# A change to a kernel

A Trainium2 kernel in Tile. Each change is traced through the code before it is run; then its result is given, and at the end why.

## The reference

~~~python
import math
import jax, jax.numpy as jnp
from jax import lax
import numpy as np
D_MODEL = 1024
BATCH = 1
SEQ = 2048
DEPTH = 1
CHUNK = 64
Q_BLOCK = 128
SB_HEADS = 16
SB_HEAD_DIM = 64
SB_WIDTH = SB_HEADS * SB_HEAD_DIM
CV_WIDTH = D_MODEL
CV_KERNEL = 31
LN_EPS = 1e-5
DEEPNORM_ALPHA = (2.0 * DEPTH) ** 0.25
DEEPNORM_BETA = (8.0 * DEPTH) ** -0.25
SPLIT_SIZES = (SB_WIDTH, SB_WIDTH, SB_WIDTH, SB_WIDTH, CV_WIDTH, CV_WIDTH, CV_WIDTH, D_MODEL, D_MODEL)
IN_WIDTH = sum(SPLIT_SIZES)
SPLIT_POINTS = tuple(int(i) for i in np.cumsum(SPLIT_SIZES)[:-1])
kernel_name = "stickbreak_conformer_gated_hybrid"
def _layer_norm(x, g, b):
    xf = x.astype(jnp.float32)
    mu = jnp.mean(xf, axis=-1, keepdims=True)
    var = jnp.mean(jnp.square(xf - mu), axis=-1, keepdims=True)
    y = (xf - mu) * lax.rsqrt(var + LN_EPS) * g.astype(jnp.float32) + b.astype(jnp.float32)
    return y.astype(x.dtype)
def _stick_breaking_attention(q, k, v):
    seq = q.shape[1]
    scale = 1.0 / math.sqrt(q.shape[-1])
    qf = q.astype(jnp.float32) * scale
    kf = k.astype(jnp.float32)
    vf = v.astype(jnp.float32)
    outs = []
    for start in range(0, seq, Q_BLOCK):
        end = start + Q_BLOCK
        logits = jnp.einsum('bqhd,bkhd->bhqk', qf[:, start:end], kf[:, :end])
        t_idx = start + jnp.arange(Q_BLOCK)[:, None]
        s_idx = jnp.arange(end)[None, :]
        mask = s_idx < t_idx
        log_not_beta = jnp.where(mask, jax.nn.log_sigmoid(-logits), 0.0)
        later = lax.cumsum(log_not_beta, axis=3, reverse=True) - log_not_beta
        weights = jnp.where(mask, jnp.exp(jax.nn.log_sigmoid(logits) + later), 0.0)
        outs.append(jnp.einsum('bhqk,bkhd->bqhd', weights, vf[:, :end]))
    return jnp.concatenate(outs, axis=1).astype(q.dtype)
def _causal_depthwise_conv(u, w, b):
    kw = w.shape[0]
    y = lax.conv_general_dilated(
        u, w[:, None, :].astype(u.dtype), window_strides=(1,), padding=[(kw - 1, 0)],
        dimension_numbers=('NWC', 'WIO', 'NWC'), feature_group_count=u.shape[-1])
    return y + b.astype(u.dtype)
def _hybrid_layer(x, w_in, w_sb_proj, conv_w, conv_b, conv_ln_g, conv_ln_b,
                  w_cv_proj, w_out, ln_g, ln_b):
    bsz, seq, _ = x.shape
    h = x @ w_in
    q, k, v, z_sb, c_val, c_gate, z_cv, g_sb, g_cv = jnp.split(h, SPLIT_POINTS, axis=-1)
    to_heads = lambda t: t.reshape(bsz, seq, SB_HEADS, SB_HEAD_DIM)
    o_sb = _stick_breaking_attention(to_heads(q), to_heads(k), to_heads(v)).reshape(bsz, seq, SB_WIDTH)
    y_sb = (o_sb * jax.nn.silu(z_sb)) @ w_sb_proj
    u = c_val * jax.nn.sigmoid(c_gate)
    u = _causal_depthwise_conv(u, conv_w, conv_b)
    u = jax.nn.silu(_layer_norm(u, conv_ln_g, conv_ln_b))
    y_cv = (u * jax.nn.silu(z_cv)) @ w_cv_proj
    merged = jax.nn.sigmoid(g_sb) * y_sb + jax.nn.sigmoid(g_cv) * y_cv
    return _layer_norm(DEEPNORM_ALPHA * x + merged @ w_out, ln_g, ln_b)
def setup_inputs(seed: int = 0) -> dict:
    key = jax.random.key(seed)
    ks = jax.random.split(key, 14)
    n = lambda kk, shape: jax.random.normal(kk, shape, dtype=jnp.float32)
    x = n(ks[0], (BATCH, SEQ, D_MODEL))
    ln_in_g = 1.0 + 0.02 * n(ks[1], (D_MODEL,))
    ln_in_b = 0.02 * n(ks[2], (D_MODEL,))
    w_in = n(ks[3], (DEPTH, D_MODEL, IN_WIDTH)) * D_MODEL ** -0.5
    w_sb_proj = n(ks[4], (DEPTH, SB_WIDTH, D_MODEL)) * (SB_WIDTH ** -0.5) * DEEPNORM_BETA
    conv_w = n(ks[5], (DEPTH, CV_KERNEL, CV_WIDTH)) * CV_KERNEL ** -0.5
    conv_b = 0.02 * n(ks[6], (DEPTH, CV_WIDTH))
    conv_ln_g = 1.0 + 0.02 * n(ks[7], (DEPTH, CV_WIDTH))
    conv_ln_b = 0.02 * n(ks[8], (DEPTH, CV_WIDTH))
    w_cv_proj = n(ks[9], (DEPTH, CV_WIDTH, D_MODEL)) * (CV_WIDTH ** -0.5) * DEEPNORM_BETA
    w_out = n(ks[10], (DEPTH, D_MODEL, D_MODEL)) * (D_MODEL ** -0.5) * DEEPNORM_BETA
    ln_post_g = 1.0 + 0.02 * n(ks[11], (DEPTH, D_MODEL))
    ln_post_b = 0.02 * n(ks[12], (DEPTH, D_MODEL))
    return {"x": x, "ln_in_g": ln_in_g, "ln_in_b": ln_in_b, "w_in": w_in,
            "w_sb_proj": w_sb_proj, "conv_w": conv_w, "conv_b": conv_b,
            "conv_ln_g": conv_ln_g, "conv_ln_b": conv_ln_b, "w_cv_proj": w_cv_proj,
            "w_out": w_out, "ln_post_g": ln_post_g, "ln_post_b": ln_post_b}
def reference(x, ln_in_g, ln_in_b, w_in, w_sb_proj, conv_w, conv_b, conv_ln_g, conv_ln_b,
              w_cv_proj, w_out, ln_post_g, ln_post_b):
    h = _layer_norm(x, ln_in_g, ln_in_b)
    for l in range(DEPTH):
        h = _hybrid_layer(h, w_in[l], w_sb_proj[l], conv_w[l], conv_b[l], conv_ln_g[l],
                          conv_ln_b[l], w_cv_proj[l], w_out[l], ln_post_g[l], ln_post_b[l])
    return h
_first_inputs = setup_inputs
def setup_inputs(seed=0):
    import zlib
    import numpy as np
    out = dict(_first_inputs(seed))
    spreads = {}
    factors = {'ln_in_b': 2.759,
     'conv_b': 8.0,
     'conv_ln_g': 8.0,
     'conv_ln_b': 8.0,
     'ln_post_g': 2.829,
     'ln_post_b': 2.887}
    for name, (base, spread) in spreads.items():
        noise = np.random.default_rng([zlib.crc32(name.encode()), seed]).standard_normal(out[name].shape)
        drawn = base * np.exp(spread * noise) if base else spread * noise
        out[name] = __import__('jax').numpy.asarray(drawn.astype(out[name].dtype))
    for name, factor in factors.items():
        out[name] = (out[name] * factor).astype(out[name].dtype)
    return out
_narrow_inputs = setup_inputs
def setup_inputs(seed=0):
    out = dict(_narrow_inputs(seed))
    wider = {'conv_ln_g': 6.74, 'conv_ln_b': 7.01, 'ln_post_g': 3.18, 'ln_post_b': 3.18}
    for name, times in wider.items():
        mean = out[name].mean()
        out[name] = (mean + times * (out[name] - mean)).astype(out[name].dtype)
    return out
_drawn_inputs = setup_inputs
def setup_inputs(seed=0):
    import zlib
    import numpy as np
    out = dict(_drawn_inputs(seed))
    spreads = {}
    factors = {}
    for name, (base, spread) in spreads.items():
        noise = np.random.default_rng([zlib.crc32(name.encode()), seed]).standard_normal(out[name].shape)
        drawn = base * np.exp(spread * noise) if base else spread * noise
        out[name] = __import__('jax').numpy.asarray(drawn.astype(out[name].dtype))
    for name, factor in factors.items():
        out[name] = (out[name] * factor).astype(out[name].dtype)
    return out
~~~

## The kernel

This version passes the check below.

~~~python
from contextlib import ExitStack
import concourse.bass as bass
import concourse.tile as tile
from concourse import mybir
from concourse.masks import make_identity
from concourse._compat import with_exitstack
F32 = mybir.dt.float32
F32R = mybir.dt.float32r
AF = mybir.ActivationFunctionType
ALU = mybir.AluOpType
P = 128
S = 2048
D = 1024
KB = D // P
CH = 512
NCH = S // CH
HALF = 1024
NPAIR = 8
KW = 31
EPS = 1e-5
ALPHA = 2.0 ** 0.25
QS = 0.125
LOW = 10_000_000
NBW = 4
LEAD = 5.0
QW = 256
COL_Q, COL_K, COL_V, COL_Z, COL_CV, COL_CG, COL_ZC, COL_GS, COL_GC = [i * D for i in range(9)]
@with_exitstack
def layer_kernel(ctx: ExitStack, tc, x, w_in, w_sb, w_cv, w_out, vecs, cw, rows, out):
    nc = tc.nc
    PS = bass.MemoryType.PSUM
    ctx.enter_context(tc.manual_schedule(engines={mybir.EngineType.PE}))
    const = ctx.enter_context(tc.tile_pool(name="const", bufs=1))
    ident = const.tile([P, P], F32, name="ident")
    make_identity(nc, ident)
    ones = const.tile([P, P], F32, name="ones")
    nc.gpsimd.memset(ones, 1.0 / D)
    vec = const.tile([P, 5, KB], F32, name="vec")
    nc.sync.dma_start(out=vec, in_=vecs)
    g_in, b_in, c_b, c_g, c_lb = (vec[:, i, :] for i in range(5))
    cwt = const.tile([P, KB, KW], F32, name="cwt")
    nc.sync.dma_start(out=cwt, in_=cw)
    csum = const.tile([P, KB, (KW + 1) // 2], F32, name="csum")
    nc.vector.tensor_copy(out=csum, in_=cwt[:, :, KW - 1::-2])
    nc.vector.tensor_tensor(out=csum[:, :, :KW // 2], in0=csum[:, :, :KW // 2], in1=cwt[:, :, KW - 2::-2], op=ALU.add)
    mhalf = const.tile([P, 1], F32, name="mhalf")
    nc.gpsimd.memset(mhalf, -0.5)
    mrs = const.tile([P, S // P, 2], F32, name="mrs")
    def dram(shape, dt, name):
        return tc.dram_tile(shape, dt, name=name)
    def dma(dst, src):
        nc.sync.dma_start(out=dst.bitcast(F32) if dst.dtype == F32R else dst,
                          in_=src.bitcast(F32) if src.dtype == F32R else src)
    CM = [(c, m) for c in range(NCH) for m in range(KB)]
    asb = {(c, m): dram([P, CH], F32, f"asb{c}_{m}") for c, m in CM}
    acv = {(c, m): dram([P, CH], F32, f"acv{c}_{m}") for c, m in CM}
    mdr = {(c, m): dram([P, CH], F32, f"mdr{c}_{m}") for c, m in CM}
    pdr = {(c, m): dram([P, CH], F32, f"pdr{c}_{m}") for c, m in CM}
    qdr = {(c, m): dram([2, P, CH], F32R, f"qdr{c}_{m}") for c, m in CM}
    kdr = {(c, m): dram([2, P, CH], F32R, f"kdr{c}_{m}") for c, m in CM}
    vdr = {(c, m, a): dram([P, 4, P], F32R, f"vdr{c}_{m}_{a}") for c, m in CM for a in (0, 1)}
    gat = {(c, m, e): dram([P, CH], F32, f"gat{c}_{m}{e}") for c, m in CM for e in ("s", "c", "z", "b", "u")}
    xdr = {(c, e): dram([P, KB, CH], F32R, f"xdr{c}_{e}") for c in (2, 3) for e in (0, 1)}
    ydr = {(h, m): dram([P, 2, HALF // 2], F32, f"ydr{h}_{m}") for h in (0, 1) for m in range(KB)}
    ydq = {(h, m): dram([P, 2, HALF // 2], F32, f"ydq{h}_{m}") for h in (0, 1) for m in range(KB)}
    def split(src, hi, lo):
        nc.scalar.activation(hi, src, AF.Copy)
        nc.vector.tensor_tensor(out=lo, in0=src, in1=hi.bitcast(F32), op=ALU.subtract)
    def rsqrt_eps(dst, var, n):
        nc.gpsimd.tensor_scalar(out=dst, in0=var, scalar1=EPS, scalar2=None, op0=ALU.add)
        nc.gpsimd.tensor_tensor(out=dst, in0=dst, in1=mhalf.to_broadcast([P, n]), op=ALU.pow)
    xa = ctx.enter_context(tc.tile_pool(name="xa", bufs=2))
    wp = ctx.enter_context(tc.tile_pool(name="wp", bufs=2))
    sg_p = ctx.enter_context(tc.tile_pool(name="sg", bufs=2))
    cv_p = ctx.enter_context(tc.tile_pool(name="cv", bufs=1))
    sm = ctx.enter_context(tc.tile_pool(name="sm", bufs=4))
    mm_p = ctx.enter_context(tc.tile_pool(name="mmp", bufs=2, space=PS))
    tp_p = ctx.enter_context(tc.tile_pool(name="tpp", bufs=2, space=PS))
    def st(dt=F32):
        return sg_p.tile([P, CH], dt, name="st", tag="st", bufs=6)
    def tpt():
        return tp_p.tile([P, CH], F32, name="tp")
    def load_w(src, col):
        hi = wp.tile([P, KB, P], F32R, name="whi", bufs=2)
        lo = wp.tile([P, KB, P], F32R, name="wlo", bufs=2)
        for g in range(2):
            ks = slice(g * 4, g * 4 + 4)
            raw = wp.tile([P, 4, P], F32, name="wraw", bufs=2)
            nc.sync.dma_start(out=raw, in_=src.rearrange("(kb p) n -> p kb n", p=P)[:, ks, col:col + P])
            split(raw, hi[:, ks], lo[:, ks])
        return hi, lo
    class Fill:
        def __init__(self):
            self.pieces = []
            self.blocks = []
            self.later = []
        def add(self, cost, fn):
            self.pieces.append((cost, fn))
            for e in self.later:
                e[0] -= 1
            due = [e[1] for e in self.later if e[0] <= 0]
            self.later = [e for e in self.later if e[0] > 0]
            self.pieces += due
        def delay(self, n, cost, fn):
            self.later.append([n, (cost, fn)])
        def parts(self, src, col, xs, use):
            b = {"src": (src, col)}
            me = len(self.blocks)
            self.blocks.append(b)
            def weights(n):
                if n < len(self.blocks) and "w" not in self.blocks[n]:
                    self.blocks[n]["w"] = load_w(*self.blocks[n]["src"])
            def chunk(c, acts):
                box = {}
                def piece(g):
                    if g == 0:
                        weights(me)
                        box["ps"] = mm_p.tile([P, CH], F32, name="mm")
                    if g == 2:
                        weights(me + 1)
                    wh, wl = b["w"]
                    xh, xl = acts()
                    for kb in (2 * g, 2 * g + 1):
                        for n, (l, r) in enumerate(((wh, xh), (wh, xl), (wl, xh))):
                            nc.tensor.matmul(box["ps"], lhsT=l[:, kb], rhs=r[:, kb], start=(kb == 0 and n == 0),
                                             stop=(kb == KB - 1 and n == 2))
                    if g == 3:
                        with tc.high_priority(offset=500):
                            use(c, box["ps"])
                return [(1.3, lambda g=g: piece(g)) for g in range(4)]
            return [chunk(c, acts) for c, acts in xs]
        def extend(self, pieces):
            for p_ in pieces:
                self.add(*p_)
        def block(self, src, col, xs, use, after=None):
            for (c, _), p_ in zip(xs, self.parts(src, col, xs, use)):
                self.extend(p_)
                if after:
                    after(self, c)
        def pair(self, one, two, between=()):
            (a0, a1), (b0, b1) = self.parts(*one), self.parts(*two)
            for k, p_ in enumerate(between):
                self.delay(1 + k, *p_)
            self.extend(a0 + b0)
            assert not between or not self.later
            self.extend(b1 + a1)
    xt = {}
    def half(h):
        return (2 * h + 1, 2 * h)
    def xs(h):
        return [(c, lambda c=c: xt[c]) for c in half(h)]
    def prep(c):
        rows_ = []
        def load():
            for j in range(4):
                rb = c * 4 + j
                bs = sm.tile([P, 2, 6], F32, name="bs")
                xr = [kv.tile([P, CH], F32, name="xr", tag="k2" if j < 2 else "v2", bufs=8) for _ in range(2)]
                for q in range(2):
                    nc.sync.dma_start(out=xr[q], in_=x[rb * P:(rb + 1) * P, q * CH:(q + 1) * CH])
                    nc.vector.bn_stats(out=bs[:, q], in_=xr[q])
                nc.vector.bn_aggr(out=mrs[:, rb], in_=bs)
                rsqrt_eps(mrs[:, rb, 1:2], mrs[:, rb, 1:2], 1)
                for q in range(2):
                    nc.vector.tensor_scalar(out=xr[q], in0=xr[q], scalar1=mrs[:, rb, 0:1], scalar2=mrs[:, rb, 1:2],
                                            op0=ALU.subtract, op1=ALU.mult)
                rows_.append(xr)
        def turn(kb):
            if kb == 0:
                xt[c] = (xa.tile([P, KB, CH], F32R, name="xh"), xa.tile([P, KB, CH], F32R, name="xl"))
            xh, xl = xt[c]
            tp = tpt()
            for j in range(4):
                nc.tensor.transpose(out=tp[:, j * P:(j + 1) * P],
                                    in_=rows_[j][kb // 4][:, kb % 4 * P:(kb % 4 + 1) * P], identity=ident)
            f = st()
            nc.scalar.activation(f, tp, AF.Identity, scale=g_in[:, kb:kb + 1], bias=b_in[:, kb:kb + 1])
            split(f, xh[:, kb], xl[:, kb])
            if c >= 2 and kb == KB - 1:
                dma(xdr[c, 0], xh)
                dma(xdr[c, 1], xl)
        return load, [(0.44, lambda kb=kb: turn(kb)) for kb in range(KB)]
    def reprep(c):
        xt[c] = (xa.tile([P, KB, CH], F32R, name="xh"), xa.tile([P, KB, CH], F32R, name="xl"))
        for e in range(2):
            dma(xt[c][e], xdr[c, e])
    def use_qk(dr, i):
        def use(c, ps):
            hi, lo = st(F32R), st(F32R)
            split(ps, hi, lo)
            dma(dr[c, i][0], hi)
            dma(dr[c, i][1], lo)
        return use
    def block_v(F, i, h):
        vs = {}
        def use(c, ps):
            vs[c] = st()
            nc.scalar.activation(vs[c], ps, AF.Copy)
        def turn(c):
            tp = tpt()
            for j in range(4):
                nc.tensor.transpose(out=tp[:, j * P:(j + 1) * P], in_=vs[c][:, j * P:(j + 1) * P], identity=ident)
            for a in range(2):
                t = st(F32R)
                tv = t.rearrange("p (b e d) -> p b e d", b=4, e=2)
                split(tp.rearrange("p (b e d) -> p b e d", b=4, e=2)[:, :, a], tv[:, :, a], tv[:, :, 1 - a])
                dma(vdr[c, i, a], tv.rearrange("p b e d -> p b (e d)"))
        F.block(w_in, COL_V + i * P, xs(h), use, after=lambda F, c: F.delay(3, 0.44, lambda: turn(c)))
    def silu_to(i, e):
        def use(c, ps):
            s = st()
            nc.scalar.activation(s, ps, AF.Sigmoid)
            nc.vector.tensor_tensor(out=s, in0=ps, in1=s, op=ALU.mult)
            dma(gat[c, i, e], s)
        return use
    def sig_to(i, e):
        def use(c, ps):
            s = st()
            nc.scalar.activation(s, ps, AF.Sigmoid)
            dma(gat[c, i, e], s)
        return use
    def even_odd(t):
        return t.rearrange("p (e n) -> p n e", e=2)
    def block_u(F, m, h):
        sg = {}
        def use_g(c, ps):
            sg[c] = sg_p.tile([P, CH], F32, name="gt", bufs=2)
            nc.scalar.activation(sg[c], ps, AF.Sigmoid)
        def use_v(c, ps):
            u = st()
            nc.vector.tensor_tensor(out=even_odd(u), in0=ps, in1=sg[c], op=ALU.mult)
            dma(gat[c, m, "u"], u)
            if c == 2 * h:
                slow.extend(conv(m, h))
        F.block(w_in, COL_CG + m * P, xs(h), use_g)
        F.block(w_in, COL_CV + m * P, xs(h), use_v)
    H0, H1 = (KW + 1) // 2, KW // 2
    HN = HALF // 2
    def conv(m, h):
        n = HN + H1
        def load():
            u = cv_p.tile([P, 2, HN + H0], F32, name="cu")
            for q in range(2):
                dma(u[:, :, q * 256:(q + 1) * 256], gat[2 * h + q, m, "u"].rearrange("p (e n) -> p e n", e=2))
            if h == 1:
                nc.gpsimd.memset(u[:, :, HN:HN + H1], 0.0)
            else:
                dma(u[:, :, HN:HN + H1], gat[2, m, "u"].rearrange("p (e n) -> p e n", e=2)[:, :, :H1])
            return u
        def run():
            u = load()
            for _ in range(4):
                yield
            d0 = cv_p.tile([P, n], F32, name="cd")
            y = cv_p.tile([P, 2, HN], F32, name="cy")
            u0, u1, y0, y1 = u[:, 0], u[:, 1], y[:, 0], y[:, 1]
            nc.vector.tensor_scalar(out=y1, in0=u1[:, :HN], scalar1=csum[:, m, 0:1], scalar2=c_b[:, m:m + 1],
                                    op0=ALU.mult, op1=ALU.add)
            yield
            def tap(dst, src, j, t, first):
                nc.vector.scalar_tensor_tensor(out=dst, in0=src[:, j:j + HN], scalar=t, in1=first, op0=ALU.mult, op1=ALU.add)
            for j in range(1, H0):
                tap(y1, u1, j, csum[:, m, j:j + 1], y1)
                yield
            nc.vector.tensor_tensor(out=d0, in0=u0[:, :n], in1=u1[:, :n], op=ALU.subtract)
            yield
            nc.vector.tensor_tensor(out=u1[:, :n - 1], in0=u0[:, 1:n], in1=u1[:, :n - 1], op=ALU.subtract)
            yield
            for j in range(H0):
                tap(y0, d0, j, cwt[:, m, KW - 1 - 2 * j:KW - 2 * j], y0 if j else y1)
                yield
            for j in range(H1):
                tap(y1, u1, j, cwt[:, m, KW - 2 - 2 * j:KW - 1 - 2 * j], y1)
                yield
            dma(ydr[h, m], y)
        return [run()]
    def conv_ln(c):
        nb = CH // P
        sums = []
        box = {}
        hs = slice(c % 2 * 256, c % 2 * 256 + 256)
        h = c // 2
        def add_sums(n, src):
            if len(sums) == n:
                sums.append(sg_p.tile([P, CH], F32, name="sum", bufs=1))
                nc.vector.tensor_copy(out=sums[n], in_=src)
            else:
                nc.vector.tensor_tensor(out=sums[n], in0=src, in1=sums[n], op=ALU.add)
        def copied(ps):
            dst = sg_p.tile([P, CH], F32, name="mu", bufs=1)
            nc.scalar.activation(dst, ps, AF.Copy)
            return dst
        def s1(m):
            y = st()
            dma(y.rearrange("p (e n) -> p e n", e=2), ydr[h, m][:, :, hs])
            add_sums(0, y)
        def s2(m):
            y = st()
            dma(y.rearrange("p (e n) -> p e n", e=2), ydr[h, m][:, :, hs])
            nc.vector.tensor_tensor(out=y, in0=y, in1=box["mu"], op=ALU.subtract)
            dma(ydq[h, m][:, :, hs], y.rearrange("p (e n) -> p e n", e=2))
            nc.scalar.activation(y, y, AF.Square)
            add_sums(1, y)
        def m1():
            ps = tpt()
            nc.tensor.matmul(ps, lhsT=ones, rhs=sums[0], start=True, stop=True)
            box["mu"] = copied(ps)
        def m2():
            ps = tpt()
            for b in range(nb):
                nc.tensor.matmul(ps[:, b:b + 1], lhsT=sums[1][:, b * P:(b + 1) * P], rhs=ones[:, 0:1], start=True, stop=True)
            v = sm.tile([P, nb], F32, name="var", bufs=2)
            nc.vector.tensor_copy(out=v, in_=ps[:, :nb])
            rsqrt_eps(v, v, nb)
            box["v"] = v
        def m3():
            ps = tpt()
            for b in range(nb):
                rb = sm.tile([P, P], F32, name="rb", bufs=1)
                nc.vector.tensor_copy(out=rb, in_=box["v"][:, b:b + 1].to_broadcast([P, P]))
                nc.tensor.matmul(ps[:, b * P:(b + 1) * P], lhsT=rb, rhs=ident, start=True, stop=True)
            box["rs"] = copied(ps)
        def s3(m):
            y, s, z = st(), st(), st()
            dma(y.rearrange("p (e n) -> p e n", e=2), ydq[h, m][:, :, hs])
            dma(z, gat[c, m, "z"])
            nc.vector.tensor_tensor(out=y, in0=y, in1=box["rs"], op=ALU.mult)
            nc.scalar.activation(s, y, AF.Sigmoid, scale=c_g[:, m:m + 1], bias=c_lb[:, m:m + 1])
            nc.scalar.activation(y, y, AF.Identity, scale=c_g[:, m:m + 1], bias=c_lb[:, m:m + 1])
            nc.vector.tensor_tensor(out=y, in0=y, in1=s, op=ALU.mult)
            nc.vector.tensor_tensor(out=z, in0=even_odd(y), in1=z, op=ALU.mult)
            dma(acv[c, m], z)
        wait = [lambda: None] * 2
        return ([(lambda m=m: s1(m)) for m in range(KB)] + wait + [m1] + [(lambda m=m: s2(m)) for m in range(KB)] + wait + [m2]
                + wait + [m3] + [(lambda m=m: s3(m)) for m in range(KB)])
    def attention(at, kv, lg_p, pv_p):
        dd = at.tile([P, HALF + 1], F32, name="dd", bufs=1)
        nc.gpsimd.memset(dd, 0.0)
        nc.vector.tensor_copy(out=dd[:, 1:129], in_=ident)
        zero = at.tile([P, 1], F32, name="zero", bufs=1)
        nc.gpsimd.memset(zero, 0.0)
        og = {}
        def head(i, a, h):
            k2, v2, qd, ql = {}, {}, {}, {}
            chunks = half(h)
            def load():
                for c in chunks:
                    qs = slice(a * 64, a * 64 + 64)
                    qd[c] = kv.tile([P, CH], F32R, name="qd", bufs=4)
                    for e in range(2):
                        dma(qd[c][e * 64:e * 64 + 64], qdr[c, i][0][qs])
                    ql[c] = kv.tile([64, CH], F32R, name="ql", bufs=4)
                    dma(ql[c], qdr[c, i][1][qs])
                for c in ([1, 0, 2, 3] if h == 0 else [3, 2]):
                    k2[c] = kv.tile([P, CH], F32R, name="k2", bufs=8)
                    for e in range(2):
                        dma(k2[c][e * 64:e * 64 + 64], kdr[c, i][e][qs])
                    v2[c] = kv.tile([P, 4, P], F32R, name="v2", bufs=8)
                    dma(v2[c], vdr[c, i, a])
            po = {}
            steps = []
            for qc in (2 * chunks[0] + 1, 2 * chunks[0], 2 * chunks[1] + 1, 2 * chunks[1]):
                r0 = qc * QW
                pieces = [(r0, HALF), (HALF, S)] if h == 0 else [(r0, S)]
                prev = {}
                for pi, (lo, hi) in enumerate(pieces):
                    steps.append(make_step(i, a, qc, lo, hi, pi == 0, pi == len(pieces) - 1, k2, v2, qd, ql, po, prev,
                                           load if not steps else None))
            return steps
        def make_step(i, a, qc, lo, hi, diag, last, k2, v2, qd, ql, po, prev, load):
            c, q = qc // 2, qc % 2
            hs = slice(a * 64, a * 64 + 64)
            ls = slice(64 - a * 64, 128 - a * 64)
            tiles = {}
            items_l = []
            for j in range(2):
                s0 = lo + (j * P if diag else 0)
                segs = []
                s = s0
                while s < hi:
                    e = min(hi, (s // CH + 1) * CH)
                    segs.append((s, e))
                    s = e
                for n, (s, e) in enumerate(segs):
                    def fn(j=j, s0=s0, s=s, e=e, first=(n == 0), end=(n == len(segs) - 1)):
                        if load and first and j == 0:
                            load()
                        if first:
                            nb = at.tile([P, HALF + 1], F32, name="nb", bufs=NBW)
                            be = at.tile([P, HALF], F32, name="be", bufs=2)
                            tiles[j] = nb, be
                            if diag:
                                nc.gpsimd.memset(nb[:, 0:1], 0.0)
                            else:
                                nc.gpsimd.tensor_copy(out=nb[:, 0:1], in_=prev[j])
                        nb, be = tiles[j]
                        w = e - s
                        kc, ko = s // CH, s % CH
                        js = slice(q * QW + j * P, q * QW + (j + 1) * P)
                        lg = lg_p.tile([P, CH], F32, name="lg")
                        nc.tensor.matmul(lg[:, :w], lhsT=qd[c][:, js], rhs=k2[kc][:, ko:ko + w], start=True, stop=False)
                        nc.tensor.matmul(lg[:, :w], lhsT=ql[c][:, js], rhs=k2[kc][0:64, ko:ko + w], start=False, stop=True)
                        o = s - s0
                        nc.scalar.activation(nb[:, 1 + o:1 + o + w], lg[:, :w], AF.Sigmoid, scale=-QS)
                        nc.scalar.activation(be[:, o:o + w], lg[:, :w], AF.Sigmoid, scale=QS)
                        if end:
                            w = hi - s0
                            n = w if last else w + 1
                            nc.vector.tensor_tensor_scan(
                                out=nb[:, :n], data0=nb[:, :n], data1=dd[:, :n] if diag else zero.to_broadcast([P, n]),
                                initial=1.0, op0=ALU.mult, op1=ALU.add)
                            if not last:
                                prev[j] = nb[:, w:w + 1]
                            nc.vector.tensor_tensor(out=nb[:, :w], in0=nb[:, :w], in1=be[:, :w], op=ALU.mult)
                    items_l.append((0.43 * (e - s) / CH, fn))
            items_t = []
            nt = (hi - lo) // 256
            for t in range(nt):
                box = {}
                def turn(t=t, box=box):
                    tp = tpt()
                    at_ = 0
                    box["mm"] = []
                    for sb in (1, 0):
                        off = t * 256 + sb * P
                        o0 = at_
                        for j in range(2):
                            if diag and j * P > off:
                                continue
                            so = off - (j * P if diag else 0)
                            nc.tensor.transpose(out=tp[:, at_:at_ + P], in_=tiles[j][0][:, so:so + P], identity=ident)
                            at_ += P
                        box["mm"].append((lo + off, o0, at_ - o0))
                    th = at.tile([P, CH], F32R, name="th", bufs=2)
                    tl = at.tile([P, CH], F32R, name="tl", bufs=2)
                    with tc.high_priority(offset=500):
                        split(tp[:, :at_], th[:, :at_], tl[:, :at_])
                    box["t"] = th, tl
                def pv(t=t, box=box):
                    if c not in po:
                        po[c] = pv_p.tile([P, CH], F32, name="pv")
                    o = po[c][:, q * QW:(q + 1) * QW]
                    for n, (s, o0, w) in enumerate(box["mm"]):
                        lv = v2[s // CH][:, (s % CH) // P]
                        for e, tt in enumerate(box["t"]):
                            nc.tensor.matmul(o[:, :w], lhsT=lv, rhs=tt[:, o0:o0 + w],
                                             start=(diag and t == 0 and n == 0 and e == 0),
                                             stop=(last and t == nt - 1 and n == 1 and e == 1))
                    if last and t == nt - 1 and q == 0:
                        with tc.high_priority(offset=500):
                            done(i, a, c, po.pop(c), hs, ls)
                items_t.append(((0.33 if diag and t == 0 else 0.44, turn), (0.33 if diag and t == 0 else 0.44, pv)))
            return items_l, items_t
        def done(i, a, c, ps, hs, ls):
            s = st()
            if a == 0:
                og[i, c] = sg_p.tile([P, CH], F32, name="og", bufs=2)
            g = og[i, c]
            nc.scalar.activation(s[hs], ps[ls], AF.Copy)
            nc.vector.tensor_tensor(out=g[hs], in0=ps[hs], in1=s[hs], op=ALU.add)
            if a == 1:
                z = st()
                dma(z, gat[c, i, "b"])
                nc.vector.tensor_tensor(out=g, in0=g, in1=z, op=ALU.mult)
                dma(asb[c, i], g)
        return head
    def weave_attention(steps):
        ls = []
        pos = 0
        for n, (li, ti) in enumerate(steps):
            for k, it in enumerate(li):
                ls.append((pos + k * len(ti) / len(li) - LEAD, n, it))
            pos += len(ti)
        outl, np_ = [], 0
        queue = []
        pos = 0
        tile_of = []
        for n, (li, ti) in enumerate(steps):
            for t, (turn, pv) in enumerate(ti):
                while np_ < len(ls):
                    p, m, it = ls[np_]
                    if not (m <= n or (p <= pos and 2 * (m + 1) <= 2 * n + NBW)):
                        break
                    outl.append((n, m, it))
                    np_ += 1
                if len(queue) == 2:
                    outl.append((n, n, queue.pop(0)))
                outl.append((n, n, turn))
                queue.append(pv)
                pos += 1
        return outl + [(n, n, it) for it in queue]
    acts = {}
    def load_acts(key, src, c):
        def load(m):
            if m == 0:
                acts[key] = xa.tile([P, KB, CH], F32R, name="xh"), xa.tile([P, KB, CH], F32R, name="xl")
            hi, lo = acts[key]
            raw = st()
            dma(raw, src[c, m])
            split(raw, hi[:, m], lo[:, m])
        return [lambda m=m: load(m) for m in range(KB)]
    def branch(F, n, c):
        def use_s(m):
            def use(c, ps):
                g = st()
                dma(g, gat[c, m, "s"])
                nc.vector.tensor_tensor(out=g, in0=ps, in1=g, op=ALU.mult)
                dma(pdr[c, m], g)
            return use
        def use_c(m):
            def use(c, ps):
                g, a = st(), st()
                dma(g, gat[c, m, "c"])
                dma(a, pdr[c, m])
                nc.vector.tensor_tensor(out=g, in0=ps, in1=g, op=ALU.mult)
                nc.vector.tensor_tensor(out=g, in0=g, in1=a, op=ALU.add)
                dma(mdr[c, m], g)
            return use
        for m in range(KB):
            F.block(w_sb if n == "s" else w_cv, m * P, [(c, lambda: acts[n, c])], (use_s if n == "s" else use_c)(m))
    srcs = {"s": asb, "c": acv, "m": mdr}
    output_ = []
    def units(F, us, after):
        for k, (n, c) in enumerate(us):
            if k == 0 and after:
                for l in load_acts((n, c), srcs[n], c):
                    F.add(0, l)
            nxt = us[k + 1] if k + 1 < len(us) else after
            if nxt:
                for m, l in enumerate(load_acts(nxt, srcs[nxt[0]], nxt[1])):
                    F.delay(1 + 3 * m, 0, l)
            if n == "m":
                output_[0](F, c)
            else:
                branch(F, n, c)
    def fill_qkv(F, h, i, between=()):
        one = (w_in, COL_K + i * P, xs(h), use_qk(kdr, i))
        two = (w_in, COL_Q + i * P, xs(h), use_qk(qdr, i))
        if between:
            F.pair(one, two, between)
        else:
            F.block(*one)
            F.block(*two)
        block_v(F, i, h)
        F.delay(9, 0, lambda: ready.__setitem__((h, i), True))
    ready = {}
    slow = []
    F = Fill()
    n_done = [0]
    def slow_step():
        with tc.high_priority(offset=-800):
            while slow and next(slow[0], slow) is slow:
                slow.pop(0)
    def emit_fill(to):
        while n_done[0] < min(to, len(F.pieces)):
            cost, fn = F.pieces[n_done[0]]
            fn()
            n_done[0] += 1
            if cost > 1:
                slow_step()
    with ExitStack() as s2:
        kv = s2.enter_context(tc.tile_pool(name="kv", bufs=2))
        at = s2.enter_context(tc.tile_pool(name="at", bufs=2))
        lg_p = s2.enter_context(tc.tile_pool(name="lgp", bufs=2, space=PS))
        pv_p = s2.enter_context(tc.tile_pool(name="pvp", bufs=2, space=PS))
        head = attention(at, kv, lg_p, pv_p)
        blocks = {"z": (COL_Z, "b"), "c": (COL_ZC, "z"), "g": (COL_GS, "s"), "h": (COL_GC, "c")}
        def args(h, e, m):
            col, dst = blocks[e]
            return w_in, col + m * P, xs(h), (silu_to if e in "zc" else sig_to)(m, dst)
        def other(h, e, m):
            if e == "u":
                block_u(F, m, h)
            else:
                F.block(*args(h, e, m))
        steps, spans = [], []
        norm = conv_ln(3) + conv_ln(2)
        for h in (1, 0):
            (load1, turn1), (load0, turn0) = prep(2 * h + 1), prep(2 * h)
            F.pieces.insert(max(0, len(F.pieces) - 24), (0, load1))
            if h:
                F.add(0, load0)
            F.extend(turn1)
            if not h:
                F.add(0, load0)
            fill_qkv(F, h, 0, turn0)
            begin = len(F.pieces) + (6 if h else 0)
            if spans:
                spans.append((spans[-1][1], begin))
            others = [(e, m) for m in range(KB) for e in ("uch" if h else "ucgh")]
            for i in range(NPAIR):
                if i + 1 < NPAIR:
                    fill_qkv(F, h, i + 1)
                if h and i == NPAIR - 1:
                    F.pair(args(h, "z", i), args(h, *others.pop()))
                else:
                    other(h, "z", i)
                for _ in range(3 if h else 4):
                    if not others:
                        break
                    other(h, *others.pop(0))
                    if h == 0 and i >= 1:
                        for q in range(4):
                            if norm:
                                F.delay(1 + 2 * q, 0.1, norm.pop(0))
            end = len(F.pieces)
            if h == 0:
                F.add(0, lambda: [reprep(c) for c in half(1)])
                for m in range(KB):
                    other(1, "g", m)
                units(F, [("s", 3), ("s", 2), ("c", 3), ("c", 2)], ("s", 1))
                end = len(F.pieces) - 40
            np_ = NPAIR - 1 if h else NPAIR
            spans += [(begin + (end - begin) * i // np_, begin + (end - begin) * (i + 1) // np_) for i in range(np_)]
            for i in range(NPAIR):
                for a in range(2):
                    steps += [((0 if h else NPAIR) + i, st_) for st_ in head(i, a, h)]
        pair_of = [p_ for p_, _ in steps]
        items = weave_attention([st_ for _, st_ in steps])
        work = {}
        for n, _, (cost, _) in items:
            work[pair_of[n]] = work.get(pair_of[n], 0) + cost
        seen = {}
        at_fill = 0
        for n, own, (cost, fn) in items:
            p_ = pair_of[n]
            lo, hi = spans[p_]
            k = seen.get(p_, 0)
            seen[p_] = k + cost
            at_fill = max(at_fill, lo + int((hi - lo) * k / work[p_]))
            emit_fill(at_fill)
            o_ = pair_of[own]
            while (1 - o_ // NPAIR, o_ % NPAIR) not in ready:
                at_fill = n_done[0] + 1
                emit_fill(at_fill)
            fn()
    with ExitStack() as s2:
        cp = s2.enter_context(tc.tile_pool(name="cp", bufs=1))
        mo_p = s2.enter_context(tc.tile_pool(name="mo", bufs=4, space=PS))
        bc = cp.tile([P, 4, D], F32, name="bc")
        woh = cp.tile([P, KB, D], F32R, name="woh")
        wol = cp.tile([P, KB, D], F32R, name="wol")
        def load_out(kb):
            raw = cv_p.tile([P, 2 * (HN + H0)], F32, name="raw", tag="cu")[:, :D]
            nc.sync.dma_start(out=raw, in_=w_out[kb * P:(kb + 1) * P, :])
            split(raw, woh[:, kb], wol[:, kb])
        def load_rows():
            nc.sync.dma_start(out=bc, in_=rows.unsqueeze(0).to_broadcast([P, 4, D]))
            for q in range(2):
                nc.scalar.activation(bc[:, q], bc[:, q], AF.Copy, scale=ALPHA)
        F.delay(50, 0, load_rows)
        for kb in range(KB):
            F.delay(9 + 5 * kb, 0, lambda kb=kb: load_out(kb))
        def output(F, c):
            def unit(j, z, q, g, box):
                def fn():
                    rb = c * 4 + j
                    mh, ml = acts["m", c]
                    js = slice(j * P, (j + 1) * P)
                    if q == 0 and g == 0:
                        z.append(cv_p.tile([P, D], F32, name="z", tag="cy") if j % 2 else cp.tile([P, D], F32, name="z"))
                        nc.sync.dma_start(out=z[0], in_=x[rb * P:(rb + 1) * P, :])
                        nc.vector.tensor_scalar(out=z[0], in0=z[0], scalar1=mrs[:, rb, 0:1], scalar2=mrs[:, rb, 1:2],
                                                op0=ALU.subtract, op1=ALU.mult)
                        nc.vector.tensor_tensor(out=z[0], in0=z[0], in1=bc[:, 0], op=ALU.mult)
                        nc.vector.tensor_tensor(out=z[0], in0=z[0], in1=bc[:, 1], op=ALU.add)
                    if g == 0:
                        box["ps"] = mo_p.tile([P, CH], F32, name="mo")
                    ps = box["ps"]
                    qs = slice(q * CH, (q + 1) * CH)
                    for kb in (2 * g, 2 * g + 1):
                        for n, (a, b) in enumerate(((mh, woh), (mh, wol), (ml, woh))):
                            nc.tensor.matmul(ps, lhsT=a[:, kb, js], rhs=b[:, kb, qs], start=(kb == 0 and n == 0),
                                             stop=(kb == KB - 1 and n == 2))
                    if g < 3:
                        return
                    zs = z[0][:, qs]
                    nc.vector.tensor_tensor(out=zs, in0=ps, in1=zs, op=ALU.add)
                    if q == 0:
                        z.append(sm.tile([P, 2, 6], F32, name="bs"))
                    nc.vector.bn_stats(out=z[1][:, q], in_=zs)
                    if q == 1:
                        finish(rb, *z)
                return fn
            def finish(rb, z, bs):
                mv = sm.tile([P, 2], F32, name="mv")
                nc.vector.bn_aggr(out=mv, in_=bs)
                rsqrt_eps(mv[:, 1:2], mv[:, 1:2], 1)
                nc.vector.tensor_scalar(out=z, in0=z, scalar1=mv[:, 0:1], scalar2=mv[:, 1:2],
                                        op0=ALU.subtract, op1=ALU.mult)
                nc.vector.tensor_tensor(out=z, in0=z, in1=bc[:, 2], op=ALU.mult)
                nc.vector.tensor_tensor(out=z, in0=z, in1=bc[:, 3], op=ALU.add)
                nc.sync.dma_start(out=out[rb * P:(rb + 1) * P, :], in_=z)
            for j in range(4):
                z = []
                for q in range(2):
                    box = {}
                    for g in range(4):
                        F.add(1.3, unit(j, z, q, g, box))
        output_.append(output)
        norm = conv_ln(1) + conv_ln(0)
        for k in range(len(norm)):
            F.delay(4 + 4 * k // 3, 0.1, norm[k])
        units(F, [("s", 1), ("s", 0), ("m", 3), ("m", 2), ("c", 1), ("c", 0), ("m", 1), ("m", 0)], None)
        emit_fill(len(F.pieces))
def kernel(**inputs):
    import numpy as np
    import concourse.bacc as bacc
    from concourse.bass_utils import run_bass_kernel_spmd
    def chan(v):
        return v.reshape(KB, P).T
    a = {n: np.asarray(v) for n, v in inputs.items()}
    ins = {
        "x": a["x"][0, ::-1],
        "w_in": a["w_in"][0],
        "w_sb": a["w_sb_proj"][0],
        "w_cv": a["w_cv_proj"][0],
        "w_out": a["w_out"][0],
        "vecs": np.stack([chan(a["ln_in_g"]), chan(a["ln_in_b"]), chan(a["conv_b"][0]), chan(a["conv_ln_g"][0]),
                          chan(a["conv_ln_b"][0])], axis=1),
        "cw": a["conv_w"][0].T.reshape(KB, P, KW).transpose(1, 0, 2),
        "rows": np.stack([a["ln_in_g"], a["ln_in_b"], a["ln_post_g"][0], a["ln_post_b"][0]]),
    }
    ins = {n: np.ascontiguousarray(v) for n, v in ins.items()}
    nc = bacc.Bacc("TRN2", target_bir_lowering=False, num_devices=1)
    args = [nc.dram_tensor(f"in_{n}", v.shape, mybir.dt.from_np(v.dtype), kind="ExternalInput").ap() for n, v in ins.items()]
    args.append(nc.dram_tensor("out_0", (S, D), F32, kind="ExternalOutput").ap())
    with tile.TileContext(nc) as tc:
        layer_kernel(tc, *args)
    r = run_bass_kernel_spmd(nc, [{f"in_{n}": v for n, v in ins.items()}], core_ids=[0])
    return np.ascontiguousarray(r.results[0]["out_0"][::-1])[None]
~~~

## The check

Each version is built for the chip and then run in the instruction-level simulator with its race detector on. The run must end, and the outputs must be finite and agree with the reference within bounds. A version can fail by a data race, a semaphore race, a deadlock, NaN or inf, wrong values, a read of memory that it has not written, or a refusal by the build. The simulator fills memory that was never written with NaN and refuses most reads of bytes that still belong to an earlier tile. Tile gives a tile its slot at its first write; tiles of one tag take their slots in the order in which the code first writes them, while other ready work may be reordered; a deadlock over slots is found when the kernel is built.

## Change 1, to the kernel above

~~~diff
--- before.py
+++ after.py
@@ -235,6 +235,7 @@
         F.block(w_in, COL_CG + m * P, xs(h), use_g)
         F.block(w_in, COL_CV + m * P, xs(h), use_v)
     H0, H1 = (KW + 1) // 2, KW // 2
+    ysum = {}
     HN = HALF // 2
     def conv(m, h):
         n = HN + H1
@@ -273,52 +274,50 @@
                 tap(y1, u1, j, cwt[:, m, KW - 2 - 2 * j:KW - 1 - 2 * j], y1)
                 yield
             dma(ydr[h, m], y)
+            if m == 0:
+                ysum[h] = cv_p.tile([P, 2, HN], F32, name="ys")
+                nc.vector.tensor_copy(out=ysum[h], in_=y)
+            else:
+                nc.vector.tensor_tensor(out=ysum[h], in0=ysum[h], in1=y, op=ALU.add)
         return [run()]
     def conv_ln(c):
         nb = CH // P
-        sums = []
         box = {}
         hs = slice(c % 2 * 256, c % 2 * 256 + 256)
         h = c // 2
-        def add_sums(n, src):
-            if len(sums) == n:
-                sums.append(sg_p.tile([P, CH], F32, name="sum", bufs=1))
-                nc.vector.tensor_copy(out=sums[n], in_=src)
-            else:
-                nc.vector.tensor_tensor(out=sums[n], in0=src, in1=sums[n], op=ALU.add)
         def copied(ps):
             dst = sg_p.tile([P, CH], F32, name="mu", bufs=1)
             nc.scalar.activation(dst, ps, AF.Copy)
             return dst
-        def s1(m):
-            y = st()
-            dma(y.rearrange("p (e n) -> p e n", e=2), ydr[h, m][:, :, hs])
-            add_sums(0, y)
         def s2(m):
             y = st()
             dma(y.rearrange("p (e n) -> p e n", e=2), ydr[h, m][:, :, hs])
             nc.vector.tensor_tensor(out=y, in0=y, in1=box["mu"], op=ALU.subtract)
             dma(ydq[h, m][:, :, hs], y.rearrange("p (e n) -> p e n", e=2))
             nc.scalar.activation(y, y, AF.Square)
-            add_sums(1, y)
+            if m == 0:
+                box["sq"] = sg_p.tile([P, CH], F32, name="sum", bufs=1)
+                nc.vector.tensor_copy(out=box["sq"], in_=y)
+            else:
+                nc.vector.tensor_tensor(out=box["sq"], in0=box["sq"], in1=y, op=ALU.add)
         def m1():
             ps = tpt()
-            nc.tensor.matmul(ps, lhsT=ones, rhs=sums[0], start=True, stop=True)
+            nc.tensor.matmul(ps, lhsT=ones, rhs=ysum[h][:, :, hs], start=True, stop=True)
             box["mu"] = copied(ps)
         def m2():
             ps = tpt()
             for b in range(nb):
-                nc.tensor.matmul(ps[:, b:b + 1], lhsT=sums[1][:, b * P:(b + 1) * P], rhs=ones[:, 0:1], start=True, stop=True)
+                nc.tensor.matmul(ps[:, b:b + 1], lhsT=box["sq"][:, b * P:(b + 1) * P], rhs=ones[:, 0:1], start=True, stop=True)
             v = sm.tile([P, nb], F32, name="var", bufs=2)
             nc.vector.tensor_copy(out=v, in_=ps[:, :nb])
             rsqrt_eps(v, v, nb)
             box["v"] = v
         def m3():
             ps = tpt()
+            rb = st()
+            nc.vector.tensor_copy(out=rb.rearrange("p (b r) -> p b r", b=nb), in_=box["v"].unsqueeze(2).to_broadcast([P, nb, P]))
             for b in range(nb):
-                rb = sm.tile([P, P], F32, name="rb", bufs=1)
-                nc.vector.tensor_copy(out=rb, in_=box["v"][:, b:b + 1].to_broadcast([P, P]))
-                nc.tensor.matmul(ps[:, b * P:(b + 1) * P], lhsT=rb, rhs=ident, start=True, stop=True)
+                nc.tensor.matmul(ps[:, b * P:(b + 1) * P], lhsT=rb[:, b * P:(b + 1) * P], rhs=ident, start=True, stop=True)
             box["rs"] = copied(ps)
         def s3(m):
             y, s, z = st(), st(), st()
@@ -330,16 +329,15 @@
             nc.vector.tensor_tensor(out=y, in0=y, in1=s, op=ALU.mult)
             nc.vector.tensor_tensor(out=z, in0=even_odd(y), in1=z, op=ALU.mult)
             dma(acv[c, m], z)
-        wait = [lambda: None] * 2
-        return ([(lambda m=m: s1(m)) for m in range(KB)] + wait + [m1] + [(lambda m=m: s2(m)) for m in range(KB)] + wait + [m2]
-                + wait + [m3] + [(lambda m=m: s3(m)) for m in range(KB)])
+        wait = [lambda: None] * 3
+        return ([m1] + wait + [(lambda m=m: s2(m)) for m in range(KB)] + wait + [m2] + wait + [m3]
+                + [(lambda m=m: s3(m)) for m in range(KB)])
     def attention(at, kv, lg_p, pv_p):
         dd = at.tile([P, HALF + 1], F32, name="dd", bufs=1)
         nc.gpsimd.memset(dd, 0.0)
         nc.vector.tensor_copy(out=dd[:, 1:129], in_=ident)
         zero = at.tile([P, 1], F32, name="zero", bufs=1)
         nc.gpsimd.memset(zero, 0.0)
-        og = {}
         def head(i, a, h):
             k2, v2, qd, ql = {}, {}, {}, {}
             chunks = half(h)
@@ -452,17 +450,12 @@
                 items_t.append(((0.33 if diag and t == 0 else 0.44, turn), (0.33 if diag and t == 0 else 0.44, pv)))
             return items_l, items_t
         def done(i, a, c, ps, hs, ls):
-            s = st()
-            if a == 0:
-                og[i, c] = sg_p.tile([P, CH], F32, name="og", bufs=2)
-            g = og[i, c]
+            s, g, z = st(), st(), st()
             nc.scalar.activation(s[hs], ps[ls], AF.Copy)
+            dma(z[hs], gat[c, i, "b"][hs])
             nc.vector.tensor_tensor(out=g[hs], in0=ps[hs], in1=s[hs], op=ALU.add)
-            if a == 1:
-                z = st()
-                dma(z, gat[c, i, "b"])
-                nc.vector.tensor_tensor(out=g, in0=g, in1=z, op=ALU.mult)
-                dma(asb[c, i], g)
+            nc.vector.tensor_tensor(out=g[hs], in0=g[hs], in1=z[hs], op=ALU.mult)
+            dma(asb[c, i][hs], g[hs])
         return head
     def weave_attention(steps):
         ls = []
@@ -589,17 +582,17 @@
                 spans.append((spans[-1][1], begin))
             others = [(e, m) for m in range(KB) for e in ("uch" if h else "ucgh")]
             for i in range(NPAIR):
-                if i + 1 < NPAIR:
-                    fill_qkv(F, h, i + 1)
                 if h and i == NPAIR - 1:
                     F.pair(args(h, "z", i), args(h, *others.pop()))
                 else:
                     other(h, "z", i)
+                if i + 1 < NPAIR:
+                    fill_qkv(F, h, i + 1)
                 for _ in range(3 if h else 4):
                     if not others:
                         break
                     other(h, *others.pop(0))
-                    if h == 0 and i >= 1:
+                    if h == 0 and i >= 2:
                         for q in range(4):
                             if norm:
                                 F.delay(1 + 2 * q, 0.1, norm.pop(0))
@@ -650,7 +643,7 @@
                 nc.scalar.activation(bc[:, q], bc[:, q], AF.Copy, scale=ALPHA)
         F.delay(50, 0, load_rows)
         for kb in range(KB):
-            F.delay(9 + 5 * kb, 0, lambda kb=kb: load_out(kb))
+            F.delay(6 + 7 * kb, 0, lambda kb=kb: load_out(kb))
         def output(F, c):
             def unit(j, z, q, g, box):
                 def fn():
@@ -700,7 +693,7 @@
         output_.append(output)
         norm = conv_ln(1) + conv_ln(0)
         for k in range(len(norm)):
-            F.delay(4 + 4 * k // 3, 0.1, norm[k])
+            F.delay(8 + 2 * k, 0.1, norm[k])
         units(F, [("s", 1), ("s", 0), ("m", 3), ("m", 2), ("c", 1), ("c", 0), ("m", 1), ("m", 0)], None)
         emit_fill(len(F.pieces))
 def kernel(**inputs):
~~~

### Trace

1. Hunks in order.
   - `ysum = {}` is added beside `H0, H1`.
   - `conv`, after `dma(ydr[h, m], y)`, copies or adds `y` into `ysum[h]`, a [P,2,512] tile, tag "ys", one slot in `cv_p`.
   - `conv_ln` loses `s1`/`add_sums`. `s2` keeps `box["sq"]` under tag "sum". `m1` reads `ysum[h][:, :, hs]`. `m3` builds one `st()` tile for all four blocks. The item list is now 28 long per chunk.
   - `done` drops tag "og", takes three `st()` tiles per head, reads half of `gat[..,"b"]` and writes half of `asb`.
   - The z block moves before `fill_qkv(i+1)`; norm items start at `i >= 2`; `load_out` is at 6+7kb; phase-two norm is at 8+2k.

2. Space. "ys" costs 2·512·4 = 4096 bytes per partition. "og" gave back 2·2048 = 4096, and the `rb` tile in `sm` gave back 512. The total falls by 512 bytes. PSUM tags are unchanged.

3. Are all eight adds into `ysum[1]` written before `m1` of chunk 3? `slow_step` runs once per 1.3-cost piece, and a conv yields 4+1+15+1+1+16+15 = 53 times. Count pieces from the start of `fill_qkv(1,0)`: 24, then 64 per i. Conv(m,1) is queued at 72+64m for m ≤ 6, so conv 6 starts at 456 and ends at about 509. Conv 7 is queued at 504, starts at 509 and ends at about 562. The h=0 part begins at 512; its `fill_qkv` ends at 536, and i=2 starts at 536+144 = 680. `m1` comes after that, so the sum is complete.

4. Is `ysum[0]` written while `ysum[1]` is still needed? Conv(0,0) is queued at 536+8+24+16 = 584 and ends near 637. Its `tensor_copy(out=ysum[h], in_=y)` therefore stands in the code before `m1` of chunk 3 (after 680) and before `m1` of chunk 2 (item 28, in i=3). There is one slot. The slot passes on only when all accessors of `ysum[1]` are done, so the copy waits for a later PE instruction. This needs a cycle check.

5. What the held copy blocks: `y` of conv(0,0) keeps "cy", so conv(1,0) cannot first-write its "cy", and conv(2,0) cannot get "cu". PE follows code order up to `m1` of chunk 2. The PE work there is the projections (weights, `xt`), attention (kdr, qdr, vdr), and chunk 3's `m1`, `m2`, `m3`. The last three need `ysum[1]`, `ydr[1, m]`, tags "mu", "sum" and `st`. None comes from an h=0 conv, and the convs hold no `st` slot. So `m1` of chunk 2 is reached, `ysum[1]` is released, and the copy runs. The Vector stream is not manually ordered, so ready work passes the held copy. The same shape already stands in `pair`: b0's `weights(me + 1)` asks for a third "whi" tile in two slots while a1 still reads the first. The wait is long, but not a cycle.

6. Is the `ysum[0]` sum complete before phase two? Conv(7,0) is queued near 1064 behind conv 6, which ends near 1069, so it ends near 1122. The i=7 blocks end at 1088 and the eight "g" blocks at 1152. Units follow, and `m1` of chunk 1 later still. No further "ys" tile is requested.

7. `m1` layout: `ysum[h][:, :, hs]` is [P,2,256] against a [P,512] output. Its order is e outer and n inner, the order `s2` loads `y` in, so `mu` lines up. It is 512 fp32 columns, one bank. Whether the builder compares ranks rather than element counts is not in the printed lines; the stream itself is legal. The values match the old sum, and `ones` still carries 1/D.

8. `m3`: [P,4] `unsqueeze(2)` broadcast to [P,4,128] fills `rb` with v[p,b]. Matmul b gives out[m,n] = rb[n,m] = v[n,b], the former result. `start=True` on disjoint columns of a bank clears bits only, and each product is a single matmul, so nothing accumulated is lost.

9. `done` for a=0 now reads `gat[c, i, "b"]`, formerly read only for a=1. Is it written earlier in the code?
   - h=1, i=0: the z block is the first 8 adds after `fill_qkv`, and the `ready` marker is delayed 9 adds, so attention 0 cannot start before z is emitted.
   - h=1, i=1: z ends near 67+9 = 76, while span 1 starts at 6+503/7 ≈ 78, with three of 20 turns before a `done`. Later z blocks step by 67 against 72 for the spans. For i=7 z is inside the pair, before the span that starts at `end`.
   - h=0: z_i steps by 75, or 91 once norm joins; spans step by about 103. i=0 is closed by the `ready` marker, and i=7 is near 590 against 721.

10. Partitions in `done`: `s[hs]`, `g[hs]`, `z[hs]` start in the same quadrant (0 or 64), and each Vector op has at most one PSUM input. Both heads together cover 128 rows of `asb[c, i]`. `s` dies at the add, `z` at the product and `g` at its DMA; none of these needs a later PE step. Block_v's `vs` tiles wait for PE but take at most two of the six slots, so no slot cycle forms.

11. Phase two. Chunk 1's `s3` items are k=20..27, at adds 48..62; chunk 0's end at 8+110 = 118. `load_acts` for ("c",1) starts at add 97 and for ("c",0) after 128, so `acv` is written first. `mu`/`rs` of chunk 1 end at k=27 and chunk 0's `m1` is k=28. `load_out` ends at 6+49 = 55 and `load_rows` runs at 50; unit ("m",3) starts after 64 adds. "raw" on "cu" and `z` on "cy" follow conv tiles that get released.

12. First half: 56 norm items at 16 per i fit in i=2..5, so `acv[3]` and `acv[2]` precede the "c" units.

13. Weighing: no certain fault is found. The riskiest new access is the `ysum[0]` first write ahead of the remaining `ysum[1]` reads. It is closed because `nc.tensor.matmul(ps, lhsT=ones, rhs=ysum[h][:, :, hs], ...)` for h=1 depends on nothing from an h=0 conv. The remaining doubt is a build deadlock there, or a refusal of the 3-D `rhs`. The forecast is a pass.

Verdict before the run: it passes the check (chance of passing: 80 in 100).

### Result

The version passed the check.

## Why change 1 passed

A near version produced NaN or inf:

~~~text
NonfiniteError: gat3_0b_458 has 32768 nan elements, 100%
~~~

From that version to this one:

~~~diff
--- before.py
+++ after.py
@@ -583,10 +583,10 @@
             others = [(e, m) for m in range(KB) for e in ("uch" if h else "ucgh")]
             for i in range(NPAIR):
-                if i + 1 < NPAIR:
-                    fill_qkv(F, h, i + 1)
                 if h and i == NPAIR - 1:
                     F.pair(args(h, "z", i), args(h, *others.pop()))
                 else:
                     other(h, "z", i)
+                if i + 1 < NPAIR:
+                    fill_qkv(F, h, i + 1)
                 for _ in range(3 if h else 4):
                     if not others:
~~~

The most fragile place is the read `dma(z[hs], gat[c, i, "b"][hs])` in `done`, now made for each head. Before the change only a=1 read it. For h=1, i=0 the first `done` is that of a=0, chunk 3, after 3 of pair 0's 20 turns.

With `other(h, "z", i)` ahead of `fill_qkv(F, h, i + 1)`, the z block is the first 8 adds after `fill_qkv(F, h, 0, turn0)`. `F.delay(9, 0, ...)` sets `ready` only at the ninth add, and the attention loop emits fill until `ready` is set. The write of `gat[3, 0, "b"]` therefore always stands earlier in the code.

The near version put 24 adds of `fill_qkv(F, h, 1)` first. Chunk 3's z write came with the 28th add. A span of about 72 pieces, starting at 6, reaches that `done` in the teens or twenties (an estimate), so the read was issued before any write. The message fits: `gat3_0b` is 100% NaN, and 32768 = 64·512 is exactly one head's half.

The kernel before the change had that late order too. It was protected by `if a == 1:`, which put its first read after 13 of 20 turns, near piece 61.

The rule comes from the code and the check: dependencies follow the order of emission, and unwritten memory holds NaN.

On a chip. No chip run of this version is shown, and a pass in the simulator leaves that open.

The trace in hindsight. The forecast was right. Step 9 decided it: it asked whether the read for a=0 finds `gat[c, i, "b"]` written, and closed it with the 8 z adds against the marker at 9. The spans recount as 505/7, about 72, for h=1 and 824/8, 103, for h=0. Step 9's 503 is two short: it leaves out the last `turn` of block_v(0) and the `ready` marker, both still pending when `begin` is taken. For the same reason z of i=1 ends near 77, not 76, still before span 1 at 78. No conclusion of the trace changes. Step 13 ranked another access as riskiest, while the near version broke at step 9's place. Step 7 left open how the builder compares operand ranks; the pass settles that the build accepts this one. Step 13's doubt about a deadlock in the build is settled as well.

To carry over. When a consumer of a DRAM tile is moved earlier in a hand-woven emission order (here one read per head in place of one per pair), count the adds to the first read and to the producer's write, and find the marker that holds the reader back.
